# A change to a kernel

A Trainium2 kernel in raw Bass. Each change is traced through the code before it is run; then its result is given, and at the end why.

## The inputs

From the reference program:

~~~python
D_MODEL = 1024
BATCH = 1
SEQ = 512
DEPTH = 1
RET_HEADS = 4
RET_DK = 64
RET_DV = 128
RET_CHUNK = 128
DSA_HEADS = 8
DSA_KV_HEADS = 2
DSA_HD = 64
IDX_HEADS = 8
IDX_HD = 64
TOPK_MAX = 256
Q_BLOCK = 128
N_EXPERTS = 32
TOP_K = 4
D_EXPERT = D_MODEL
SWIGLU_LIMIT = 7.0
SWIGLU_ALPHA = 1.702
MOE_BLOCK = 128
EPS = 1e-6
RET_W = RET_HEADS * RET_DV
DSA_W = DSA_HEADS * DSA_HD
MIX_W = RET_W + DSA_W
IN_SPLITS = (RET_HEADS * RET_DK,
             RET_HEADS * RET_DK,
             RET_W,
             RET_W,
             DSA_HEADS * DSA_HD,
             DSA_KV_HEADS * DSA_HD,
             DSA_KV_HEADS * DSA_HD,
             IDX_HEADS * IDX_HD,
             IDX_HD,
             IDX_HEADS)
IN_COLS = sum(IN_SPLITS)
kernel_name = 'hybrid_retention_dsa_moe_layer'
_drawn_inputs = setup_inputs
def setup_inputs(seed: int = 0) -> dict:
    key = jax.random.key(seed)
    ks = jax.random.split(key, 16)
    f32 = jnp.float32
    def nrm(k, shape, scale):
        return jax.random.normal(k, shape, f32) * scale
    return {
        'x': nrm(ks[0], (BATCH, SEQ, D_MODEL), 1.0),
        'c': nrm(ks[1], (BATCH, D_MODEL), 1.0),
        'ada_w': nrm(ks[2], (DEPTH, D_MODEL, 6 * D_MODEL), 0.5 * D_MODEL ** -0.5),
        'ada_b': nrm(ks[3], (DEPTH, 6 * D_MODEL), 0.02),
        'norm1_g': 1.0 + nrm(ks[4], (DEPTH, D_MODEL), 0.02),
        'w_in': nrm(ks[5], (DEPTH, D_MODEL, IN_COLS), D_MODEL ** -0.5),
        'mix_scale': 1.0 + nrm(ks[6], (DEPTH, MIX_W), 0.02),
        'w_o': nrm(ks[7], (DEPTH, MIX_W, D_MODEL), MIX_W ** -0.5),
        'norm2_g': 1.0 + nrm(ks[8], (DEPTH, D_MODEL), 0.02),
        'router_w': nrm(ks[9], (DEPTH, D_MODEL, N_EXPERTS), D_MODEL ** -0.5),
        'router_b': nrm(ks[10], (DEPTH, N_EXPERTS), 0.01),
        'w_gu': nrm(ks[11], (DEPTH, N_EXPERTS, D_MODEL, 2 * D_EXPERT), D_MODEL ** -0.5),
        'b_gu': nrm(ks[12], (DEPTH, N_EXPERTS, 2 * D_EXPERT), 0.01),
        'w_down': nrm(ks[13], (DEPTH, N_EXPERTS, D_EXPERT, D_MODEL), D_EXPERT ** -0.5),
        'b_down': nrm(ks[14], (DEPTH, N_EXPERTS, D_MODEL), 0.01),
        'final_g': 1.0 + nrm(ks[15], (D_MODEL,), 0.02),
    }
def setup_inputs(seed=0):
    import zlib
    import numpy as np
    out = dict(_drawn_inputs(seed))
    spreads = {}
    factors = {'norm1_g': 3.105,
     'mix_scale': 6.937,
     'norm2_g': 11.527,
     'router_b': 21.462,
     'b_gu': 43.538,
     'b_down': 180.167,
     'final_g': 22.802}
    for name, (base, spread) in spreads.items():
        noise = np.random.default_rng([zlib.crc32(name.encode()), seed]).standard_normal(out[name].shape)
        drawn = base * np.exp(spread * noise) if base else spread * noise
        out[name] = __import__('jax').numpy.asarray(drawn.astype(out[name].dtype))
    for name, factor in factors.items():
        out[name] = (out[name] * factor).astype(out[name].dtype)
    return out
~~~

## The kernel

This version passes the check below. Parts that the changes do not touch are left out, as marked.

~~~python
import math
from contextlib import ExitStack
import numpy as np
import concourse.bass as bass
from concourse import mybir
ALU = mybir.AluOpType
ACT = mybir.ActivationFunctionType
AX = mybir.AxisListType
F32 = mybir.dt.float32
F32R = mybir.dt.float32r
BF16 = mybir.dt.bfloat16
I32 = mybir.dt.int32
U32 = mybir.dt.uint32
P = 128
D = 1024
S = 512
T = S // P
KD = D // P
EPS = 1e-6
RH, RDV = 4, 128
# ... lines 21 to 23 left out
E = 32
# ... lines 25 to 37 left out
SLOT = 2048
SLOTS = 6
SEQUENCE = "A" * 8 + "WWWBBBWBWBBW" + "BWBBW" * 2 + "BBWBWB" + "OOOO"
LOAD_A, LOAD_W, LOAD_B, LOAD_O = [[n for n, m in enumerate(SEQUENCE) if m == which] for which in "AWBO"]
# ... lines 42 to 44 left out
PARTS = 4
HALF = SLOT // 2
AHEAD = 4
# ... lines 48 to 57 left out
A_VT = A_AQ + 1
A_RQ = A_VT + 4
A_RK = A_RQ + 2
# ... lines 61 to 72 stand in the diff
PAIRS = [(q, 4 + (q ^ 1)) for q in range(4)]
STEPS = 4 * T
TURN_LAG, VALUE_LAG = 3, 5
# ... lines 76 to 78 left out
def build(nc, x, c, ada_w, ada_b, norm1_g, w_in, mix_scale, w_o, norm2_g, router_w, router_b,
# ... lines 80 to 84 left out
    xn2_dram = nc.dram_tensor("xn2_rows", (S, D), F32, kind="Internal").ap()
    g_dram = nc.dram_tensor("g_rows", (2, D), F32, kind="Internal").ap()
    sum_dram = nc.dram_tensor("sum_rows", (S + P, D), F32, kind="Internal").ap()
    gate_dram = nc.dram_tensor("gate_rows", (S * K, 1), F32, kind="Internal").ap()
    ctx = ExitStack()
    with ctx:
        def sb(name, shape, dt=F32):
            return ctx.enter_context(nc.sbuf_tensor(name, shape, dt))
        def sem(name):
            return ctx.enter_context(nc.semaphore(name))
# ... lines 95 to 100 stand in the diff
        area_at = nc.sbuf_base - 4 * AREA
        def view(at, *dims):
            n = int(np.prod(dims))
            assert at + n <= AREA, (at, dims)
            v = area[:, at:at + n]
            if len(dims) == 2:
                v = v.rearrange("p (a b) -> p a b", a=dims[0])
            if len(dims) == 3:
                v = v.rearrange("p (a b c) -> p a b c", a=dims[0], b=dims[1])
            return v
        iqT = view(0, 4, S)
# ... lines 112 to 124 left out
        RS_W = [S - P * m for m in range(T)]
        RS_AT = [sum(RS_W[:m]) for m in range(T)]
        rs = view(9760, 2, sum(RS_W))
        pr = view(9760, 4, 2, S)
        NEG_AT = [0, 128, 384, 768]
        neg = view(13856, 1280)
        rel = view(15136, 3, S)
        score = view(16672, 1152)
        SC_AT = [None, 0, 256, 640]
        work = view(17824, 512)
# ... lines 135 to 141 stand in the diff
        isq = view(4608, 2 * K, P)
        isl = view(5632, 2 * K, P)
        xg = view(16384, D)
        xgT = view(4608, KD, P)
        uc = view(11264, D)
        ys = view(12288, D)
        sg = view(13312, D)
        act = view(17408, D)
        g2_row = view(9216, D)
        fg_row = view(10240, D)
        b_raw = view(11264, 3 * D)
        b_part = view(14336, 3 * D // 2).bitcast(BF16)[0:96, :]
        ident = sb("ident", [P, P])
# ... lines 155 to 158 left out
        after = dist[:, P:2 * P]
# ... lines 160 to 165 left out
        vecT = sb("vecT", [P, 72])
# ... lines 167 to 170 left out
        modB = sb("modB", [P, 16])
        a1 = sb("a1", [P, KD])
        a2 = sb("a2", [P, KD])
        ss = sb("ss", [P, 16])
        rt = sb("rt", [P, 16])
        ri = sb("ri", [P, 16])
# ... lines 177 to 181 left out
        rb = sb("rb", [P, E])
# ... lines 183 to 200 left out
        prT = nc.alloc_sbuf_tensor_at("prT", [P, 4, T, S], F32, offset=-(-nc.sbuf_base // 32) * 32)
        e_hi = sb("e_hi", [P, PARTS, SLOT], F32R)
        e_lo_at = [nc.sbuf_base, nc.sbuf_base + 4 * SLOT, area_at, area_at + 4 * SLOT]
        e_lo = [nc.alloc_sbuf_tensor_at(f"e_lo{n}", [P, SLOT], F32R, offset=at) for n, at in enumerate(e_lo_at)]
        act_hi = nc.alloc_sbuf_tensor_at("act_hi", [P, KD, P], F32R, offset=area_at + 4 * 5632)
        act_lo = nc.alloc_sbuf_tensor_at("act_lo", [P, KD, P], F32R, offset=area_at + 4 * 6656)
# ... lines 207 to 213 stand in the diff
        x_hi = sb("x_hi", [P, KD, P], F32R)
        x_lo = sb("x_lo", [P, KD, P], F32R)
        g_vals, g_bias = ring[0:1, 4 * SLOT:5 * SLOT], ring[0:1, 5 * SLOT:6 * SLOT]
# ... lines 217 to 230 left out
        landed = [sem(f"landed{i}") for i in range(SLOTS)]
        raw_in = [sem(f"raw_in{i}") for i in range(SLOTS)]
        hi_ready, lo_ready, chunk_used = sem("hi_ready"), sem("lo_ready"), sem("chunk_used")
        xhi_ready, xlo_ready = sem("xhi_ready"), sem("xlo_ready")
# ... lines 235 to 241 stand in the diff
        csig_ready = sem("csig_ready")
        rms_root, rms_inv = sem("rms_root"), sem("rms_inv")
# ... lines 244 to 246 left out
        affine_ready = sem("affine_ready")
        rel_added, rgsig_ready = sem("rel_added"), sem("rgsig_ready")
        decay_raw, decay_ready = sem("decay_raw"), sem("decay_ready")
        g_bias_in, g_stored = sem("g_bias_in"), sem("g_stored")
        g1_in = sem("g1_in")
        ro_full, ro_taken, ro_summed, ret_ready = (sem("ro_full"), sem("ro_taken"), sem("ro_summed"),
                                                   sem("ret_ready"))
        scales_ready = sem("scales_ready")
# ... lines 255 to 261 stand in the diff
        places_ready, places_used = sem("places_ready"), sem("places_used")
        table_in, table_full = sem("table_in"), sem("table_full")
# ... lines 264 to 279 left out
        def slot(n):
            s = n % SLOTS
            return ring[:, s * SLOT:(s + 1) * SLOT]
# ... lines 283 to 304 left out
        def abank(j):
            return bank[j % 3]
        def hbank(k):
            return bank[1 + k % 7]
        def dbank(j):
            return bank[3] if j == D_RG + T - 1 else bank[4 + j % 3]
        class Opening:
# ... lines 312 to 315 left out
            def raw_slot(self, c):
                return (c + 4) % SLOTS
            def landed(self, c):
                s = self.raw_slot(c)
                return raw_in[s], 16 * ((self.n0 + c + 4) // SLOTS + (1 if s >= 4 else 0))
        class Later:
# ... lines 322 to 325 left out
            def raw_slot(self, c):
                return c % SLOTS
# ... lines 328 to 333 stand in the diff
        def half_cols(n):
            return slice((n % 2) * 512, (n % 2) * 512 + 512)
        block = ctx.enter_context(nc.Block())
        @block.sync
        def _(sp):
            sp.dma_start(cs[:], c.rearrange("o (p k) -> p (o k)", p=P)).then_inc(small_in, 16)
            sp.dma_start(vec_in[0:48, :], ada_b.rearrange("o (j p) -> (o j) p", p=P)).then_inc(small_in, 16)
            sp.dma_start(vec_in[48:56, :], norm1_g.rearrange("o (j p) -> (o j) p", p=P)).then_inc(small_in, 16)
            sp.dma_start(vec_in[56:64, :], norm2_g.rearrange("o (j p) -> (o j) p", p=P)).then_inc(small_in, 16)
            sp.dma_start(vec_in[64:72, :], mix_scale.rearrange("o (j p) -> (o j) p", p=P)).then_inc(small_in, 16)
            for t in range(T):
                sp.dma_start(xs[:, t, :], x[t * P:(t + 1) * P, :]).then_inc(x_in[t], 16)
            def load(n, dst, src):
                sp.dma_start(dst, src).then_inc(landed[n % SLOTS], 16)
# ... lines 348 to 351 left out
            def slot_free(n):
                which = SEQUENCE[n]
                if which == "A":
                    sp.wait_ge(ada_used, LOAD_A.index(n) + 1)
                elif which == "B":
                    k, half = divmod(LOAD_B.index(n), 2)
                    sp.wait_ge(rest_used[half], k + 1)
                elif which == "W":
                    sp.wait_ge(w_lo_ready, 2 * LOAD_W.index(n) + 2)
            def w_in_load(i, n):
                if i == 0:
                    d = wcols(n, 136)
                    sp.dma_start(d[:, :, 0:64], win[:, :, 2816:2880]).then_inc(key_in, 16)
                    sp.dma_start(d[:, :, 64:128], win[:, :, 2816:2880]).then_inc(key_in, 16)
                    load(n, d[:, :, 128:136], win[:, :, 2880:2888])
                elif i in (4, 5):
                    d = wcols(n)
                    for a in range(2):
                        for b in range(2):
# ... lines 371 to 373 left out
                            if (a, b) == (1, 1):
                                q.then_inc(landed[n % SLOTS], 16)
# ... lines 376 to 394 left out
            def gu_chunk(period, c, e):
                s = period.raw_slot(c)
                sp.dma_start(raw(s), w_gu[e, c * P:(c + 1) * P, :]).then_inc(raw_in[s], 16)
            def down_chunk(period, c, q, e):
                s = period.raw_slot(c)
                src = w_down[e, 2 * q * P:(2 * q + 2) * P, :].rearrange("(p k) n -> p k n", k=2)
                sp.dma_start(raw(s).rearrange("p (k n) -> p k n", k=2), src).then_inc(raw_in[s], 16)
            def raw_free(period, c):
                sp.wait_ge(lo_ready, period.at(c) - (SLOTS - 1))
            def opening(i, e):
                period = Opening(i)
# ... lines 406 to 415 stand in the diff
            def steady(i, e, e_before):
                period = Later(i)
# ... lines 418 to 432 left out
            sp.wait_ge(tables_ready, 1)
# ... lines 434 to 443 left out
            sp.wait_ge(all_scattered, 1)
            for t in range(T):
                sp.dma_start(xs[:, t, :], sum_dram[t * P:(t + 1) * P, :]).then_inc(y_in[t], 16)
            for n in range(2 * T):
                t, cols = n // 2, half_cols(n)
                sp.wait_ge(out_ready, n + 1)
                sp.dma_start(out[t * P:(t + 1) * P, cols], xs[:, t, cols]).then_inc(out_done, 16)
            sp.wait_ge(out_done, 16 * 2 * T)
        @block.gpsimd
        def _(pool):
# ... lines 454 to 479 left out
            for i, n in enumerate(B_POOL):
# ... lines 481 to 485 left out
                nc.gpsimd.tensor_tensor(o, slot(LOAD_B[n]), o, ALU.add).then_inc(rest_used[half], 1)
            pool.wait_ge(rest_used[0], KD)
            pool.wait_ge(rest_used[1], KD)
            pool.dma_start(g_bias[:, 0:D], ada_b[0:1, 2 * D:3 * D]).then_inc(g_bias_in, 16)
            pool.dma_start(g_bias[:, D:2 * D], ada_b[0:1, 5 * D:6 * D]).then_inc(g_bias_in, 16)
            pool.wait_ge(dve_taken, D_RG + T)
# ... lines 492 to 505 left out
            done(nc.gpsimd.iota(spare_row, pattern=[[0, 1]], base=S, channel_multiplier=1,
# ... lines 507 to 509 left out
            pool.wait_ge(dve_taken, D_GROW + 4)
            pool.dma_start(g_dram.rearrange("(o a) d -> o (a d)", o=1), g_vals).then_inc(g_stored, 16)
# ... lines 512 to 519 stand in the diff
                pool.dma_start(b_raw[32 * j:32 * j + 32, 0:2048], b_gu).then_inc(bias_in, 16)
                pool.dma_start(b_raw[32 * j:32 * j + 32, 2048:3072], b_down).then_inc(bias_in, 16)
            done(nc.gpsimd.memset(xg, 0.0))
            pool.dma_start(g2_row, g_dram[1].partition_broadcast(P)).then_inc(last_rows_in, 16)
            pool.dma_start(fg_row, final_g.partition_broadcast(P)).then_inc(last_rows_in, 16)
            for t in range(T):
                pool.wait_ge(xn2_ready, t + 1)
                pool.dma_start(xn2_dram[t * P:(t + 1) * P, :], xn2[:, t, :]).then_inc(xn2_stored, 16)
                pool.wait_ge(x2_ready, 2 * t + 2)
                pool.dma_start(sum_dram[t * P:(t + 1) * P, :], xs[:, t, :]).then_inc(sum_stored, 16)
            pool.dma_start(sum_dram[S:S + P, :], xs[:, 0, :]).then_inc(sum_stored, 16)
# ... lines 531 to 538 left out
            def choose_bias(sel, at, ready):
                pool.tensor_copy(sel[:], hot96[:, at].broadcast_to((96, P))).then_inc(ready, 1)
# ... lines 541 to 558 left out
            def store(i, before, now):
# ... lines 560 to 572 left out
                pool.indirect_dma_start(out=sum_dram,
                                        out_offset=bass.IndirectOffsetOnAxis(ap=aidx[:, 0:1], axis=0),
                                        in_=ys, in_offset=None, bounds_check=last_sum, oob_is_err=True,
                                        compute_op=ALU.add).then_inc(scattered, 16)
# ... lines 577 to 608 left out
        def _(a):
# ... lines 610 to 614 left out
            def copy(dst, src, scale=1.0):
                return nc.scalar.activation(dst, src, ACT.Copy, scale=scale)
            def affine(dst, src, scale, bias):
                return nc.scalar.activation(dst, src, ACT.Identity, scale=scale, bias=bias)
# ... lines 619 to 665 left out
            def take(j, dst, scale=1.0, src=None):
                a.wait_ge(act_full, j + 1)
                copy(dst, abank(j)[:] if src is None else src, scale).then_inc(act_taken, 1)
# ... lines 669 to 676 left out
            for n in range(3 * IH):
# ... lines 678 to 681 left out
                nc.scalar.activation(rel[:, n % 3, 0:(t + 1) * P], abank(A_SC + n)[:, 0:(t + 1) * P],
                                     ACT.Relu).then_inc(act_taken, 1)
# ... lines 684 to 703 left out
            def sigmoid_rg(t):
                a.wait_ge(dve_full, D_RG + t + 1)
                if t >= 2:
                    a.wait_ge(dve_taken, D_RG + t - 1)
                nc.scalar.activation(rel[:, t % 2, :], dbank(D_RG + t)[:], ACT.Sigmoid).then_inc(rgsig_ready, 1)
# ... lines 709 to 720 left out
            for h in range(RH):
# ... lines 722 to 726 left out
                copy(ro[:, :, h, :], b[:].rearrange("p (t e) -> p t e", t=T)).then_inc(ro_taken, 1)
# ... lines 728 to 734 left out
            def turned(i):
                q, t = divmod(i, T)
                a.wait_ge(turned_full, 2 * i + 1)
                if q >= 2:
                    a.wait_ge(values_full, q - 1)
                copy(prT[:, 2 * (q % 2), 0:t + 1, t * P:(t + 1) * P],
                     bank[4][:, 0:(t + 1) * P].rearrange("p (m n) -> p m n", n=P)).then_inc(turned_even, 1)
            def values_out(half):
# ... lines 743 to 753 stand in the diff
                if i < STEPS:
                    probs(i)
# ... lines 756 to 790 stand in the diff
                    a.wait_ge(chunk_used, period.at(c) - (PARTS - 1))
                copy(e_hi[:, c % PARTS, :], raw(period.raw_slot(c))).then_inc(hi_ready, 1)
            def x_parts(i):
                for half in range(2):
                    a.wait_ge(xt_full, i * 2 + (half + 1))
                    for q in range(4):
                        k = 4 * half + q
                        last = affine(xgT[:, k, :], bank[6 + half][:, q * P:(q + 1) * P], a2[:, k:k + 1],
                                      modB[:, k:k + 1])
                    last.then_inc(xt_taken, 1)
                    a.wait_ge(xt_taken, i * 2 + (half + 1))
                    copy(x_hi[:, 4 * half:4 * half + 4, :], xgT[:, 4 * half:4 * half + 4, :]).then_inc(xhi_ready, 1)
# ... lines 803 to 857 left out
        def _(pe):
            def free(j):
                if j >= 3:
                    pe.wait_ge(act_taken, j - 2)
            def dfree(j):
                if j >= 3 and j != D_RG + T - 1:
                    pe.wait_ge(dve_taken, j - 2)
            def have(n):
                pe.wait_ge(landed[n % SLOTS], 16 * (n // SLOTS + 1))
            pe.wait_ge(consts_ready, 1)
            pe.wait_ge(small_in, 16 * 5)
            pe.transpose(abank(A_VEC)[:, 0:72], vec_in, ident[0:72, 0:72]).then_inc(act_full, 1)
# ... lines 870 to 882 left out
            def exact(o, left_hi, left_lo, right_hi, right_lo, first, last):
                pe.matmul(o, left_hi, right_hi, start=first, stop=False)
                pe.matmul(o, left_hi, right_lo, start=False, stop=False)
                return pe.matmul(o, left_lo, right_hi, start=False, stop=last)
# ... lines 887 to 927 left out
            def by_token(o, h, t):
                pair, rows = slice(h % AHEAD, h % AHEAD + 2), slice(t * P, (t + 1) * P)
# ... lines 930 to 934 left out
            for c in range(2):
                pe.wait_ge(w_lo_ready, 16 + 2 * c + 2)
                for t in range(T):
                    mm = by_token(dbank(D_RG + t)[:, 256 * c:256 * c + 256], 16 + 2 * c, t)
                    if c == 1:
                        mm.then_inc(dve_full, 1)
                if c == 0:
                    mm.then_inc(rg_half, 1)
            for c in range(2):
                pe.wait_ge(w_lo_ready, 20 + 2 * c + 2)
                for t in range(T):
                    j = A_RV + c * T + t
                    free(j)
                    by_token(abank(j)[:, 0:256], 20 + 2 * c, t).then_inc(act_full, 1)
# ... lines 949 to 954 left out
            for n, at in enumerate((0, 512, 3072, 3584)):
                j = D_GROW + n
                dfree(j)
                pe.matmul(dbank(j)[0:1, :], ones[:, 0:1], acc[:, at:at + 512], start=True,
                          stop=True).then_inc(dve_full, 1)
            pe.wait_ge(act_taken, A_RV + 2 * T)
            for h in range(RH):
                lo = HD * (h % 2)
                for m in range(T):
                    j = D_RS + h * T + m
                    dfree(j)
                    pe.matmul(dbank(j)[:, 0:RS_W[m]], rkT[lo:lo + HD, h // 2, m * P:(m + 1) * P],
                              rqT[lo:lo + HD, h // 2, m * P:S], start=True, stop=True).then_inc(dve_full, 1)
# ... lines 968 to 970 left out
                elif h == 1:
                    pe.wait_ge(affine_ready, 2)
                pe.wait_ge(dve_taken, D_RS + h * T + T)
# ... lines 974 to 988 left out
            def turn_probs(i):
                t = i % T
                for b, taken in enumerate((turned_even, turned_odd)):
# ... lines 992 to 994 left out
                    for m in range(t + 1):
                        mm = pe.transpose(bank[4 + b][:, m * P:(m + 1) * P], pr[:, i % 4, b, m * P:(m + 1) * P],
                                          ident[:])
                    mm.then_inc(turned_full, 1)
            def values(q):
# ... lines 1000 to 1006 stand in the diff
                        mm = pe.matmul(bank[6 + b][at:at + HD, m * P:S], av[:, m, b * HD:(b + 1) * HD],
                                       prT[:, 2 * (q % 2) + b, m, m * P:S], start=(m == 0), stop=(m == T - 1))
# ... lines 1009 to 1015 stand in the diff
            pe.wait_ge(act_taken, A_RV + 2 * T)
            pe.wait_ge(ro_taken, RH)
            pe.wait_ge(dve_taken, D_RS + T * RH)
            for i in range(STEPS + VALUE_LAG):
                if i < STEPS:
                    logits(i)
                if i == STEPS:
                    pe.wait_ge(logits_taken, 2 * STEPS)
                    pe.wait_ge(ret_ready, T * RH)
                    for k in range(RH):
                        turn_retention(k)
                if TURN_LAG <= i < STEPS + TURN_LAG:
# ... lines 1028 to 1065 stand in the diff
                pe.wait_ge(hot_ready, t + 1)
                j = D_[f"c{t}"]
                dfree(j)
                for u in range(t + 1):
                    mm = pe.matmul(dbank(j)[:, 0:E], after if u == t else ones[:], hot32[:, u, :],
                                   start=(u == 0), stop=(u == t))
                mm.then_inc(dve_full, 1)
            def places(t):
                pe.wait_ge(places_ready, t + 1)
                for k in range(K):
                    n = (t % 2) * K + k
                    mm = pe.matmul(bank[7][:, 0:P], isl[:, n, :], isq[:, n, :], start=(t == 0 and k == 0),
# ... lines 1078 to 1083 stand in the diff
            turn_rows(0)
            mixed(2, 0)
            mixed(2, 1)
# ... lines 1087 to 1104 left out
            pe.transpose(bank[1][:, 0:P], tabT, ident[:]).then_inc(table_full, 1)
# ... lines 1106 to 1124 left out
            def gate_up(period):
# ... lines 1126 to 1134 left out
                for c in range(GU):
                    pe.wait_ge(lo_ready, period.at(c) + 1)
                    for b in range(4):
                        cols = slice(b * 512, b * 512 + 512)
# ... lines 1139 to 1143 left out
            def down(period, c0):
# ... lines 1145 to 1152 left out
                for n in range(DN):
                    c = c0 + n
                    pe.wait_ge(lo_ready, period.at(c) + 1)
                    for k in range(2):
                        kk = 2 * n + k
                        for q in range(2):
                            cols = slice(k * D + q * 512, k * D + q * 512 + 512)
# ... lines 1160 to 1206 left out
        def _(v):
# ... lines 1208 to 1212 left out
            tt, ts, stt = nc.vector.tensor_tensor, nc.vector.tensor_scalar, nc.vector.scalar_tensor_tensor
# ... lines 1214 to 1258 left out
            for n in range(3 * IH):
# ... lines 1260 to 1263 left out
                stt(out=o, in0=rel[:, n % 3, 0:w], scalar=iw[:, t, h:h + 1],
                    in1=future[:, S - w:S] if h == 0 else o, op0=ALU.mult, op1=ALU.add).then_inc(rel_added, 1)
                v.wait_ge(rel_added, n + 1)
            def lo(period, c):
                v.wait_ge(hi_ready, period.at(c) + 1)
                tt(e_lo[c % PARTS][:], raw(period.raw_slot(c)), e_hi[:, c % PARTS, :].bitcast(F32),
                   ALU.subtract).then_inc(lo_ready, 1)
            def x_rest(i):
                for half in range(2):
                    v.wait_ge(xhi_ready, i * 2 + (half + 1))
                    at = slice(4 * half, 4 * half + 4)
                    tt(x_lo[:, at, :], xgT[:, at, :], x_hi[:, at, :].bitcast(F32), ALU.subtract).then_inc(xlo_ready, 1)
            def act_rest(i):
                for half in range(2):
                    v.wait_ge(ahi_ready, i * 2 + (half - 1))
                    at = slice(4 * half, 4 * half + 4)
                    tt(act_lo[:, at, :], bank[6 + half].rearrange("p (k n) -> p k n", k=4),
                       act_hi[:, at, :].bitcast(F32), ALU.subtract).then_inc(alo_ready, 1)
# ... lines 1282 to 1296 left out
            for t in range(T):
                v.wait_ge(rgsig_ready, t + 1)
                tt(rgs[:, t, :], dbank(D_RG + t)[:], rel[:, t % 2, :], ALU.mult).then_inc(dve_taken, 1)
            v.wait_ge(mod_full, 2)
            done(tt(modB[:], bank[7][:, 0:16], vecT[:, 24:40], ALU.add))
            stt(out=a2[:], in0=modB[:, 8:16], scalar=1.0, in1=vecT[:, 56:64], op0=ALU.add,
                op1=ALU.mult).then_inc(affine_ready, 1)
            v.wait_ge(g_bias_in, 32)
            for n in range(4):
                j = D_GROW + n
                v.wait_ge(dve_full, j + 1)
                tt(g_vals[:, n * 512:(n + 1) * 512], dbank(j)[0:1, :], g_bias[:, n * 512:(n + 1) * 512],
                   ALU.add).then_inc(dve_taken, 1)
            v.wait_ge(decay_ready, RH)
            for h in range(RH):
                if h >= 2:
                    v.wait_ge(ro_full, h - 1)
                for m in range(T):
                    j = D_RS + h * T + m
                    v.wait_ge(dve_full, j + 1)
                    tt(rs[:, h % 2, RS_AT[m]:RS_AT[m] + RS_W[m]], dbank(j)[:, 0:RS_W[m]],
                       decay[:, h, 0:RS_W[m]], ALU.mult).then_inc(dve_taken, 1)
# ... lines 1319 to 1330 left out
            def normalised(i):
# ... lines 1332 to 1335 left out
                for b in range(2):
                    p = pr[:, i % 4, b, 0:w]
                    ts(p, p, pinv[:, i % 4, b:b + 1], None, ALU.mult).then_inc(norm_ready, 1)
            def turned(i):
                q, t = divmod(i, T)
                v.wait_ge(turned_full, 2 * i + 2)
                if q >= 2:
                    v.wait_ge(values_full, q - 1)
# ... lines 1344 to 1349 stand in the diff
                    biased(i)
                if i == RET_FROM:
                    v.wait_ge(ro_summed, 1)
                    done(nc.vector.reciprocal(ri[:], rt[:]))
                for r in range(2 * (i - RET_FROM), 2 * (i - RET_FROM) + 2):
                    if 0 <= r < T * RH:
                        o = rgs[:, r // RH, (r % RH) * P:(r % RH + 1) * P]
                        stt(out=o, in0=ro[:, r // RH, r % RH, :], scalar=ri[:, r:r + 1], in1=o,
                            op0=ALU.mult, op1=ALU.mult).then_inc(ret_ready, 1)
                if 1 <= i < STEPS + 1:
# ... lines 1360 to 1365 stand in the diff
                o = xs[:, t, q * 512:(q + 1) * 512]
                v.wait_ge(dve_full, j + 1)
                tt(tmp, dbank(j)[:], g_row[:, q * 512:(q + 1) * 512], ALU.mult).then_inc(dve_taken, 1)
                v.wait_ge(dve_taken, j + 1)
                tt(o, o, tmp, ALU.add).then_inc(x2_ready, 1)
                v.wait_ge(x2_ready, 2 * t + q + 1)
            def inverse(t):
                v.wait_ge(rms_root, 2 + t)
                nc.vector.reciprocal(ri[:, t:t + 1], rt[:, t:t + 1]).then_inc(rms_inv, 1)
# ... lines 1375 to 1381 stand in the diff
                done(nc.vector.tensor_copy(idxf[:, t * K:(t + 1) * K], idx8[:, t, 0:K]))
                o = hot[:, t * K:(t + 1) * K, :]
                done(tt(o, iota_p[:, 0:E].unsqueeze(1).broadcast_to((P, K, E)),
                        idxf[:, t * K:(t + 1) * K].unsqueeze(2).broadcast_to((P, K, E)), ALU.is_equal))
                nc.vector.tensor_reduce(hot32[:, t, :], o.rearrange("p k e -> p e k"), AX.X,
                                        ALU.add).then_inc(hot_ready, 1)
            def place(t):
                c4 = slice(t * K, (t + 1) * K)
                j = D_[f"c{t}"]
                v.wait_ge(dve_full, j + 1)
                tt(hotC, hot[:, c4, :], dbank(j)[:, 0:E].unsqueeze(1).broadcast_to((P, K, E)),
                   ALU.mult).then_inc(dve_taken, 1)
                v.wait_ge(dve_taken, j + 1)
# ... lines 1395 to 1408 left out
                for k in range(K):
                    n = t * K + k
                    last = ts(isl[:, at + k, :], iota_p, rank[:, n:n + 1], tok4[:, n:n + 1], ALU.is_equal, ALU.mult)
                last.then_inc(places_ready, 1)
            def bias_parts():
                v.wait_ge(bias_in, 16 * 6)
                done(ts(b_raw[0:96, 1024:2048], b_raw[0:96, 1024:2048], 1.0, None, ALU.add))
                done(nc.vector.tensor_copy(b_part, b_raw[0:96, :]))
                done(tt(b_raw[0:96, :], b_raw[0:96, :], b_part, ALU.subtract))
                done(nc.vector.tensor_copy(b_part[32:64, :], b_raw[32:64, :]))
                done(nc.vector.tensor_copy(b_part[64:96, :], b_raw[64:96, :]))
# ... lines 1420 to 1425 stand in the diff
            residual(1, 1)
            inverse(1)
# ... lines 1428 to 1464 left out
            ts(sel16[:], iota_p[:, 0:16], pos[:, 0:1], flag[:, 0:1], ALU.is_equal, ALU.mult).then_inc(table_in, 1)
            tt(dgate[:], top8[:, :, 0:K], top8[:, :, 0:1].broadcast_to((P, T, K)), ALU.subtract).then_inc(gate_diff, 1)
# ... lines 1467 to 1479 left out
            tt(gates[:], gates[:], ri[:, 0:T].unsqueeze(2).broadcast_to((P, T, K)), ALU.mult).then_inc(gates_ready, 1)
# ... lines 1481 to 1484 left out
            def swiglu(i):
                v.wait_ge(up_ready, i + 1)
                v.wait_ge(glu_ready, i + 1)
                stt(out=act, in0=sg, scalar=GLU_TOP, in1=uc, op0=ALU.min, op1=ALU.mult).then_inc(act_ready, 1)
            def rows_out(i, full):
# ... lines 1490 to 1493 left out
                stt(out=ys, in0=banks[:, 2048:3072], scalar=gate, in1=g2_row, op0=ALU.mult,
                    op1=ALU.mult).then_inc(y_ready, 1)
# ... lines 1496 to 1561 left out
~~~

## The check

Each version is built for the chip and then run in the instruction-level simulator with its race detector on. The run must end, and the outputs must be finite and agree with the reference within bounds. A version can fail by a data race, a semaphore race, a deadlock, NaN or inf, wrong values, a read of memory that it has not written, or a refusal by the build. The simulator fills memory that was never written with NaN and refuses most reads of bytes that still belong to an earlier tile.

## Change 1, to the kernel above

~~~diff
--- before.py
+++ after.py
@@ -61,12 +61,14 @@
 A_RV = A_RK + 2
 A_MIX = A_RV + 2 * T
 A_H2 = A_MIX + RH
+NOT_TAKEN = RH
 D_RG = 0
 D_GROW = D_RG + T
 D_RS = D_GROW + 4
 D_WO = D_RS + T * RH
-AFTER_MIX = [f"o{t}{q}" for t in range(T - 1) for q in range(2)] + ["l0", "o30", "c0", "l1", "o31"]
+AFTER_MIX = ["o00", "rb"] + [f"o{t}{q}" for t in range(T - 1) for q in range(2)][1:] + ["l0", "o30", "c0", "l1", "o31"]
 AFTER_MIX += ["c1", "l2", "l3", "c2", "c3"]
+MIX_ORDER = [0, 1, 2, 3, 4, 6, 5, 7]
 D_ = {name: D_WO + n for n, name in enumerate(AFTER_MIX)}
 W_HALVES = 24
 B_POOL = [n for n in range(2 * KD) if n % 2 or n >= 12]
@@ -95,6 +97,7 @@
         banks = ctx.enter_context(nc.psum_tensor("bank", [P, 4096], F32))
         bank = [banks[:, 512 * i:512 * i + 512] for i in range(8)]
         ring = sb("ring", [P, SLOTS * SLOT])
+        ring_r = nc.alloc_sbuf_tensor_at("ring_r", [P, SLOTS * SLOT], F32R, offset=nc.sbuf_base - 4 * SLOTS * SLOT)
         xs = sb("xs", [P, T, D])
         AREA = 18440
         area = sb("area", [P, AREA])
@@ -135,7 +138,8 @@
         decay = view(15136, RH, S)
         sq = view(17184, 512)
         g_row = view(17408, D)
-        tmp = view(7168, 512)
+        tmp = view(15872, 512)
+        x2T = view(6656, 2, KD * P).rearrange("p b (k n) -> p b k n", k=KD)
         xn2 = view(0, T, D)
         rw = view(4096, KD, E)
         lgt = view(4352, T, E)
@@ -207,7 +211,9 @@
         with ExitStack() as first:
             h_lo = first.enter_context(nc.sbuf_tensor("h_lo", [P, KD, S], F32R))
             h_hi = first.enter_context(nc.sbuf_tensor("h_hi", [P, KD, S], F32R))
+        mix_lo = nc.alloc_sbuf_tensor_at("mix_lo", [P, KD, S], F32R, offset=-(-nc.sbuf_base // 32) * 32)
         ring_more = sb("ring_more", [P, 2 * SLOT])
+        mix_hi = nc.alloc_sbuf_tensor_at("mix_hi", [P, KD, S], F32R, offset=-(-nc.sbuf_base // 32) * 32)
         with ExitStack() as second:
             hT = second.enter_context(nc.sbuf_tensor("hT", [P, KD, S], F32))
             ro = hT[:, 0:4, :].rearrange("p t (h e) -> p t h e", h=RH)
@@ -235,7 +241,9 @@
         ada_used = sem("ada_used")
         rest_scaled, rest_used = sem("rest_scaled"), [sem("rest_used_even"), sem("rest_used_odd")]
         w_hi_ready, w_lo_ready, rg_half = sem("w_hi_ready"), sem("w_lo_ready"), sem("rg_half")
-        wo_used = sem("wo_used")
+        wo_used, wo_hi_ready, wo_lo_ready = sem("wo_used"), sem("wo_hi_ready"), sem("wo_lo_ready")
+        mix_hi_ready, mix_lo_ready = sem("mix_hi_ready"), sem("mix_lo_ready")
+        rw_ready = sem("rw_ready")
         act_full, act_taken = sem("act_full"), sem("act_taken")
         dve_full, dve_taken = sem("dve_full"), sem("dve_taken")
         dve_step, act_step, pool_step = sem("dve_step"), sem("act_step"), sem("pool_step")
@@ -255,7 +263,7 @@
         logits_full, logits_taken, prob_ready = sem("logits_full"), sem("logits_taken"), sem("prob_ready")
         inv_ready, norm_ready, turned_full = sem("inv_ready"), sem("norm_ready"), sem("turned_full")
         turned_even, turned_odd = sem("turned_even"), sem("turned_odd")
-        values_full, values_taken = sem("values_full"), sem("values_taken")
+        values_full = sem("values_full")
         x2_ready, xn2_ready, xn2_stored = sem("x2_ready"), sem("xn2_ready"), sem("xn2_stored")
         router_in = sem("router_in")
         hot_ready = sem("hot_ready")
@@ -328,6 +336,8 @@
             def landed(self, c):
                 s = c % SLOTS
                 return raw_in[s], self.i * 32 + 16 * (c // SLOTS + (1 if s >= 4 else 0))
+        wo_hi = [ring_r[:, 4 * SLOT:5 * SLOT], ring_r[:, 5 * SLOT:6 * SLOT], e_hi[:, 0, :], e_hi[:, 1, :]]
+        wo_lo = [ring_r[:, n * SLOT:(n + 1) * SLOT] for n in range(4)]
         def rows_of(t):
             rows = ring[:, t * K * D:(t + 1) * K * D] if t < T - 1 else ring_more[:]
             return rows.rearrange("p (k d) -> p k d", k=K)
@@ -406,10 +416,8 @@
                 for c in range(GU):
                     if i > 0 or c >= SLOTS:
                         raw_free(period, c)
-                    elif c == 0:
-                        sp.wait_ge(g_stored, 16)
-                    elif 2 <= c < 5:
-                        sp.wait_ge(wo_used, c - 1)
+                    elif c < 5:
+                        sp.wait_ge(wo_used, (1, 2, 1, 2, 3)[c])
                     elif c == 5:
                         sp.wait_ge(dve_full, D_["o31"] + 1)
                     gu_chunk(period, c, e)
@@ -512,8 +520,7 @@
             pool.wait_ge(g_stored, 16)
             pool.wait_ge(ro_taken, RH)
             pool.dma_start(g_row, g_dram[0].partition_broadcast(P)).then_inc(g1_in, 16)
-            pool.wait_ge(act_taken, A_MIX + RH)
-            pool.wait_ge(values_taken, 4)
+            pool.wait_ge(mix_lo_ready, KD)
             pool.dma_start(rw, router_w.rearrange("(k p) e -> p k e", p=P)).then_inc(router_in, 16)
             pool.dma_start(rb[:], router_b[0].partition_broadcast(P)).then_inc(router_in, 16)
             for j in range(3):
@@ -743,11 +750,21 @@
                 a.wait_ge(values_full, 2 * half + 2)
                 for n in range(2):
                     k = 4 + 2 * n + half
-                    copy(hT[:, k, :], bank[6 + n][:], vecT[:, 64 + k:65 + k]).then_inc(values_taken, 1)
+                    copy(mix_hi[:, k, :], bank[6 + n][:], vecT[:, 64 + k:65 + k]).then_inc(mix_hi_ready, 1)
             def retention_out(k):
                 j = A_MIX + k
                 a.wait_ge(act_full, j + 1)
-                copy(hT[:, k, :], abank(j)[:], vecT[:, 64 + k:65 + k]).then_inc(act_taken, 1)
+                copy(mix_hi[:, k, :], abank(j)[:], vecT[:, 64 + k:65 + k]).then_inc(mix_hi_ready, 1)
+            def wo_hi_part(n):
+                r = LOAD_O[n]
+                a.wait_ge(landed[r % SLOTS], 16 * (r // SLOTS + 1))
+                if n == 0:
+                    a.wait_ge(g_stored, 16)
+                if n == 2:
+                    a.wait_ge(values_full, 3)
+                copy(wo_hi[n], slot(r)).then_inc(wo_hi_ready, 1)
+            wo_hi_part(0)
+            wo_hi_part(1)
             for i in range(STEPS + VALUE_LAG):
                 if i == RET_FROM - 2:
                     nc.scalar.activation(rt[:], ss[:], ACT.Sqrt, scale=1.0 / RDV, bias=epsc[:]).then_inc(ro_summed, 1)
@@ -756,35 +773,42 @@
                 if i == STEPS:
                     for k in range(RH):
                         retention_out(k)
+                if i == STEPS + 2:
+                    wo_hi_part(2)
+                    wo_hi_part(3)
                 if TURN_LAG <= i < STEPS + TURN_LAG:
                     turned(i - TURN_LAG)
                 if i - VALUE_LAG == 2 * T:
                     values_out(0)
             values_out(1)
-            def normal(t):
+            def root(t):
                 a.wait_ge(x2_ready, 2 * t + 2)
                 done(nc.scalar.activation(xn2[:, t, :], xs[:, t, :], ACT.Square, accum_out=ss[:, t:t + 1]))
                 nc.scalar.activation(rt[:, t:t + 1], ss[:, t:t + 1], ACT.Sqrt, scale=1.0 / D,
                                      bias=epsc[:]).then_inc(rms_root, 1)
+            def normal(t):
                 a.wait_ge(rms_inv, 2 + t)
                 copy(xn2[:, t, :], xs[:, t, :], ri[:, t:t + 1]).then_inc(xn2_ready, 1)
-            def h2(t):
+            def turned_rows_out(t):
+                if t >= 2:
+                    a.wait_ge(dve_full, D_[f"l{t - 2}"] + 1)
                 for half in range(2):
                     j = A_H2 + 2 * t + half
                     a.wait_ge(act_full, j + 1)
-                    for q in range(4):
-                        k = 4 * half + q
-                        last = affine(hT[:, k, t * P:(t + 1) * P], abank(j)[:, q * P:(q + 1) * P], a2[:, k:k + 1],
-                                      modB[:, k:k + 1])
-                    last.then_inc(act_taken, 1)
+                    copy(x2T[:, t % 2, 4 * half:4 * half + 4, :],
+                         abank(j)[:].rearrange("p (k n) -> p k n", k=4)).then_inc(act_taken, 1)
+            root(0)
             normal(0)
+            turned_rows_out(0)
+            root(1)
             normal(1)
-            h2(0)
-            h2(1)
+            turned_rows_out(1)
+            root(2)
             normal(2)
-            h2(2)
+            turned_rows_out(2)
+            root(3)
+            turned_rows_out(3)
             normal(3)
-            h2(3)
             def hi(period, c):
                 a.wait_ge(*period.landed(c))
                 if period.i is not first or c >= PARTS:
@@ -1000,7 +1024,8 @@
                 pe.wait_ge(turned_even, T * q + T)
                 pe.wait_ge(turned_odd, T * q + T)
                 if q == 2:
-                    pe.wait_ge(values_taken, 2)
+                    pe.wait_ge(mix_hi_ready, 2)
+                    pe.wait_ge(mix_lo_ready, 2)
                 for m in range(T):
                     for b, h in enumerate(PAIRS[q]):
                         at = HD * (h % 2)
@@ -1009,7 +1034,9 @@
                 mm.then_inc(values_full, 1)
             def turn_retention(k):
                 j = A_MIX + k
-                free(j)
+                if k == RH - 1:
+                    pe.wait_ge(mix_hi_ready, 3)
+                    pe.wait_ge(mix_lo_ready, 3)
                 for t in range(T):
                     mm = pe.transpose(abank(j)[:, t * P:(t + 1) * P], rgs[:, t, k * P:(k + 1) * P], ident[:])
                 mm.then_inc(act_full, 1)
@@ -1028,38 +1055,46 @@
                     turn_probs(i - TURN_LAG)
                 if i >= VALUE_LAG and (i - VALUE_LAG) % T == T - 1:
                     values((i - VALUE_LAG) // T)
-            pe.wait_ge(act_taken, A_MIX + RH)
-            pe.wait_ge(values_taken, 4)
             def mixed(t, q):
                 j = D_[f"o{t}{q}"]
                 dfree(j)
-                for k in range(KD):
-                    n = LOAD_O[k // 2]
-                    if (t, q) == (0, 0) and k % 2 == 0:
-                        have(n)
-                    w = slot(n).rearrange("p (k n) -> p k n", k=2)
-                    mm = pe.matmul(dbank(j)[:], hT[:, k, t * P:(t + 1) * P], w[:, k % 2, q * 512:(q + 1) * 512],
-                                   start=(k == 0), stop=(k == KD - 1))
-                    if (t, q) == (T - 1, 1) and k % 2 == 1 and k < KD - 1:
+                for n, k in enumerate(MIX_ORDER):
+                    if (t, q) == (0, 0):
+                        pe.wait_ge(mix_lo_ready, (6, 6, 6, 6, 6, 6, 8, 8)[n])
+                        pe.wait_ge(wo_lo_ready, k // 2 + 1)
+                    rows, cols = slice(t * P, (t + 1) * P), slice((k % 2) * D + q * 512, (k % 2) * D + q * 512 + 512)
+                    mm = exact(dbank(j)[:], mix_hi[:, k, rows], mix_lo[:, k, rows], wo_hi[k // 2][:, cols],
+                               wo_lo[k // 2][:, cols], n == 0, n == KD - 1)
+                    if (t, q) == (T - 1, 1) and k in (1, 3, 5):
                         mm.then_inc(wo_used, 1)
                 mm.then_inc(dve_full, 1)
+            def router_bias():
+                pe.wait_ge(router_in, 32)
+                pe.wait_ge(affine_ready, 2)
+                j = D_["rb"]
+                dfree(j)
+                for k in range(KD):
+                    mm = pe.matmul(dbank(j)[:, 0:E], modB[:, k:k + 1].broadcast_to((P, P)), rw[:, k, :],
+                                   start=(k == 0), stop=(k == KD - 1))
+                mm.then_inc(dve_full, 1)
             def turn_rows(t):
-                pe.wait_ge(xn2_ready, t + 1)
+                pe.wait_ge(x2_ready, 2 * t + 2)
                 for half in range(2):
                     j = A_H2 + 2 * t + half
-                    free(j)
+                    if j >= A_H2 + 3:
+                        pe.wait_ge(act_taken, j - 2 - NOT_TAKEN)
                     for q in range(4):
                         at = (4 * half + q) * P
-                        mm = pe.transpose(abank(j)[:, q * P:(q + 1) * P], xn2[:, t, at:at + P], ident[:])
+                        mm = pe.transpose(abank(j)[:, q * P:(q + 1) * P], xs[:, t, at:at + P], ident[:])
                     mm.then_inc(act_full, 1)
             def router_logits(t):
-                pe.wait_ge(act_taken, A_H2 + 2 * t + 2)
+                pe.wait_ge(act_taken, A_H2 - NOT_TAKEN + 2 * t + 2)
                 if t == 0:
-                    pe.wait_ge(router_in, 32)
+                    pe.wait_ge(rw_ready, 2)
                 j = D_[f"l{t}"]
                 dfree(j)
                 for k in range(KD):
-                    mm = pe.matmul(dbank(j)[:, 0:E], hT[:, k, t * P:(t + 1) * P], rw[:, k, :],
+                    mm = pe.matmul(dbank(j)[:, 0:E], x2T[:, t % 2, k, :], rw[:, k, :],
                                    start=(k == 0), stop=(k == KD - 1))
                 mm.then_inc(dve_full, 1)
             def counts(t):
@@ -1078,6 +1113,7 @@
                                    stop=(t == T - 1 and k == K - 1))
                 mm.then_inc(places_used, 1)
             mixed(0, 0)
+            router_bias()
             mixed(0, 1)
             mixed(1, 0)
             mixed(1, 1)
@@ -1344,6 +1380,15 @@
                 nc.vector.tensor_copy(prT[:, 2 * (q % 2) + 1, 0:t + 1, t * P:(t + 1) * P],
                                       bank[5][:, 0:(t + 1) * P].rearrange("p (m n) -> p m n",
                                                                           n=P)).then_inc(turned_odd, 1)
+            def wo_lo_part(n):
+                v.wait_ge(wo_hi_ready, n + 1)
+                tt(wo_lo[n], slot(LOAD_O[n]), wo_hi[n].bitcast(F32), ALU.subtract).then_inc(wo_lo_ready, 1)
+            def mix_rest(n, k, src):
+                v.wait_ge(mix_hi_ready, n + 1)
+                stt(out=mix_lo[:, k, :], in0=src, scalar=vecT[:, 64 + k:65 + k], in1=mix_hi[:, k, :].bitcast(F32),
+                    op0=ALU.mult, op1=ALU.subtract).then_inc(mix_lo_ready, 1)
+            wo_lo_part(0)
+            wo_lo_part(1)
             v.wait_ge(ro_full, RH)
             for i in range(STEPS + TURN_LAG):
                 if i < STEPS:
@@ -1360,6 +1405,15 @@
                     normalised(i - 1)
                 if i >= TURN_LAG:
                     turned(i - TURN_LAG)
+                if i - VALUE_LAG == 2 * T:
+                    mix_rest(0, 4, bank[6][:])
+                    mix_rest(1, 6, bank[7][:])
+            for k in range(RH):
+                mix_rest(2 + k, k, abank(A_MIX + k)[:])
+            wo_lo_part(2)
+            wo_lo_part(3)
+            mix_rest(6, 5, bank[6][:])
+            mix_rest(7, 7, bank[7][:])
             v.wait_ge(g1_in, 16)
             def residual(t, q):
                 j = D_[f"o{t}{q}"]
@@ -1375,7 +1429,8 @@
             def choose(t):
                 j = D_[f"l{t}"]
                 v.wait_ge(dve_full, j + 1)
-                tt(lgt[:, t, :], dbank(j)[:, 0:E], rb[:], ALU.add).then_inc(dve_taken, 1)
+                stt(out=lgt[:, t, :], in0=dbank(j)[:, 0:E], scalar=ri[:, t:t + 1], in1=rb[:], op0=ALU.mult,
+                    op1=ALU.add).then_inc(dve_taken, 1)
                 v.wait_ge(dve_taken, j + 1)
                 done(nc.vector.max(top8[:, t, :], lgt[:, t, :]))
                 done(nc.vector.max_index(idx8[:, t, :], top8[:, t, :], lgt[:, t, :]))
@@ -1420,6 +1475,11 @@
                 done(tt(b_raw[64:96, :], b_raw[64:96, :], b_part[64:96, :], ALU.subtract))
                 nc.vector.tensor_copy(b_part[64:96, :], b_raw[64:96, :]).then_inc(bias_ready, 1)
             residual(0, 0)
+            j = D_["rb"]
+            v.wait_ge(dve_full, j + 1)
+            tt(rb[:], rb[:], dbank(j)[:, 0:E], ALU.add).then_inc(dve_taken, 1)
+            v.wait_ge(dve_taken, j + 1)
+            tt(rw, rw, a2[:].unsqueeze(2).broadcast_to((P, KD, E)), ALU.mult).then_inc(rw_ready, 2)
             residual(0, 1)
             inverse(0)
             residual(1, 0)
~~~

### Trace

1. The hunks in order:
 - Constants: `NOT_TAKEN`; `AFTER_MIX` gains "rb" after "o00"; `MIX_ORDER`.
 - `ring_r`: an F32R alias of `ring`.
 - `tmp` moves to area 15872; new `x2T` at 6656..8704.
 - `mix_lo` on the base where `ring_more` starts; `mix_hi` on the base of `hT`.
 - Semaphores: `wo_hi_ready`, `wo_lo_ready`, `mix_hi_ready`, `mix_lo_ready`, `rw_ready` added; `values_taken` removed.
 - `wo_hi` in ring slots 4, 5 and `e_hi` parts 0, 1; `wo_lo` in ring slots 0..3.
 - SP: the opening chunks wait on `wo_used`.
 - Pool: the `rw`/`rb` loads wait for `mix_lo_ready` 8.
 - ACT: outputs go to `mix_hi`, `wo_hi_part` is added, the norm is split into `root` and `normal`, and `x2T` copies replace `h2`.
 - PE: `values(2)` and `turn_retention(3)` get new waits; `mixed` uses `exact`; `router_bias` is new; `turn_rows` reads `xs`.
 - DVE: `wo_lo_part`, `mix_rest`, new logits arithmetic, scaling of `rw`.

2. Area views. `tmp` covers 15872..16384; `b_part` ends at 14336 + 1536 = 15872 and `xg` starts at 16384, so both neighbours just touch. `decay` (15136..17184) contains `tmp`, but DVE read it for D_RS earlier, and PE waits for the `dve_taken` of those reads before `mixed(0, 0)`, whose `dve_full` DVE awaits before it writes `tmp`. `x2T` starts at 6656, where `isl` (5632 + 1024) ends, and finishes at 8704, below `g2_row` at 9216. `act_lo` also sits at 6656, but it is first written in the expert phase, after the logits. No overlap in time is shown.

3. Weight slots. The sequence has 8 + 12 + 10 + 6 + 4 = 40 entries, so `LOAD_O` is 36..39, in slots 0..3. `wo_lo[n]` therefore rewrites `slot(LOAD_O[n])` in place, element for element, after `wo_hi_ready` n+1. Does `wo_hi[0]` in slot 4 overwrite `g_vals` before it is stored? `a.wait_ge(g_stored, 16)` closes that, and `wo_hi[1]` follows on the same ACT stream after that wait, with `g_bias` already consumed by the stored sums.

4. `wo_hi[2]` and `wo_hi[3]` are `e_hi` parts 0 and 1, the bytes of `prT[:, 0]` and `prT[:, 1]`, used for q = 0 and 2. ACT waits `values_full` 3, the end of `values(2)`. That protects the reads; whether that count arrives is taken up in step 12.

5. SP reuse. `mixed(3,1)` increments `wo_used` after k = 1, 3, 5. Chunk 0 (slot 4, `wo_hi[0]`) waits 1; chunk 1 (slot 5, `wo_hi[1]`) waits 2; chunks 2, 3, 4 (slots 0, 1, 2) wait 1, 2, 3; chunk 5 (slot 3) waits for o31. In `MIX_ORDER` k = 4 precedes k = 5, so count 3 covers slot 2. Closed.

6. Start of the attention loop. ACT runs `wo_hi_part(0)` and `(1)` before the loop and DVE runs `wo_lo_part(0)` and `(1)`. `g_stored` depends on `dve_taken` D_GROW+4, which DVE gives before its D_RS work, so these four calls do not wait on later DVE work.

7. Banks of the retention turns. `abank(j)` is `bank[j % 3]`, so A_MIX+3 shares a bank with A_MIX+0. The old `free(j)` waited for the ACT copy only. The new code for k == 3 is:
 `pe.wait_ge(mix_hi_ready, 3)` and `pe.wait_ge(mix_lo_ready, 3)`.
 Can both be met at the point where PE asks? The first increments of `mix_hi_ready` in ACT order are two from `values_out(0)` at i = 13 (i - 5 == 8), then one per `retention_out(k)` at i = 16. `retention_out(0)` needs only the bank filled by `turn_retention(0)`, which PE has issued. So count 3 for hi arrives.

8. The only `mix_lo_ready` increments are in `mix_rest`. DVE calls `mix_rest(0, ...)` and `mix_rest(1, ...)` inside its loop at `i - VALUE_LAG == 2 * T`, i = 13. Those need `mix_hi_ready` 1 and 2, hence `values_full` 2. `values(1)` runs on PE when (i - 5) = 7, i = 12, so both are available. The total is 2.
 The third increment is `mix_rest(2 + k, k, ...)` with k = 0. It is at the indentation of the loop header, so it comes after all of `for i in range(STEPS + TURN_LAG)`, i = 0..18.

9. What DVE needs to leave that loop. `if i >= TURN_LAG: turned(i - TURN_LAG)`, and DVE `turned(i)` has `v.wait_ge(turned_full, 2 * i + 2)`. At loop i = 16 it runs `turned(13)` and needs `turned_full` 28. At i = 18 it runs `turned(15)` and needs 32. These waits come before the third `mix_lo_ready` increment.

10. What PE has done by then. PE calls `turn_probs(i - TURN_LAG)`, two increments each. After loop i = 15 it has run `turn_probs(0..12)`, 13 × 2 = 26. At i = 16 the body first takes `if i == STEPS:`, waits `logits_taken` 32 and `ret_ready` 16, and calls `turn_retention(0..3)`. Only below that block does `turn_probs(13)` stand, which would give 27 and 28.
 The earlier waits can be met: `logits_taken` and `ret_ready` are as in the starting kernel, and DVE at i = 16 stops at `turned(13)` exactly as it did there. PE turns k = 0, 1, 2 and reaches k = 3.

11. Does anything let either side past? PE stops at `mix_lo_ready` >= 3 with the value 2. DVE stops at `turned_full` >= 28 with the value 26. PE's wait stands ahead of `turn_probs(13)` in its own stream. DVE's wait stands ahead of `mix_rest(2, 0, ...)`. The Trainium skill says each engine has its own instruction stream and that engines meet only through semaphores, so no other path supplies either increment. ACT cannot help: after `retention_out(0..2)` it waits in `retention_out(3)` for the turn PE never issues, and it has no increment of either semaphore. This is a closed two-engine cycle on every schedule.

12. The other new wait pair, in `values(2)`, asks only for 2 and 2, which step 8 supplies at i = 13; alone it would pass. At PE i = 16 it stands after the blocked turn, so `values_full` 3 of step 4 never comes either.

13. Remaining places, briefly. `mixed` needs `mix_lo_ready` 6 then 8 in the order k = 0, 1, 2, 3, 4, 6, then 5, 7; the DVE order (4, 6, 0..3, 5, 7) matches. `act_taken` is lower by RH = 4, and `NOT_TAKEN` corrects both `turn_rows` and `router_logits`. "rb" is second in `AFTER_MIX`, and PE and DVE both handle it between o00 and o01. `router_bias` reads `rw` before the scaling: DVE scales it only after `dve_full` for "rb". The logits identity ri·(x2·(a2·rw)) + (rb + modB·rw) is the former affine result. None of these is reached before the cycle.

14. Weighing. The certain fault, and the first met, is in the attention loop at PE i = 16: `turn_retention(3)` waits for a DVE subtraction queued behind transposes that PE issues only afterwards. The slot reuse and arithmetic checked elsewhere gave no earlier failure. The forecast is a deadlock, with PE held at `mix_lo_ready` 3 and DVE at `turned_full` 28.

Verdict before the run: it deadlocks (chance of passing: 2 in 100).

### Result

The version deadlocked.

~~~text
DeadlockException: Deadlock detected!
simulate(): machine quiescent with 14 timeline(s) still parked — deadlock:
  Core 0: PE waits for DVE, DVE waits for PE.
  The program has branches, so an instruction said to be still to come may never run.
  Core 0: PE is stuck at I-3032 (Matmult, kernel.py:1041): mix_lo_ready (Sem138) is 2 and must be >= 3. DVE I-5010 (TensorScalarPtr, kernel.py:1388) would add 1, but comes 6 instructions after I-5001, where DVE is stuck; 5 more instructions would add to it.
  Core 0: DVE is stuck at I-5001 (EventSemaphore, just before kernel.py:1380): turned_full (Sem173) is 26 and must be >= 28. PE I-3039 (Matmult, kernel.py:1020) would add 1, but comes 6 instructions after I-3032, where PE is stuck; 5 more instructions would add to it.
  Core 0: ACT is stuck at I-1343 (Activation, kernel.py:623): act_full (Sem140) is 62 and must be >= 63. PE I-3035 (Matmult, kernel.py:1041) would add 1, but comes 3 instructions after I-3032, where PE is stuck; 8 more instructions would add to it.
  Core 0: SP is stuck a
~~~

## Trying a fix

Steps 8 to 11 found it: the third `mix_lo_ready` (2, needs 3) is line 1388's `mix_rest(2, 0, ...)`, behind `turned(13)`, stuck at `turned_full` 26 of 28. A repair must run the retention remainders before `turned(13)`; PE's wait stays, because it protects the shared bank.

~~~diff
--- before.py
+++ after.py
@@ -1404,4 +1404,7 @@
                 if 1 <= i < STEPS + 1:
                     normalised(i - 1)
+                if i == STEPS:
+                    for k in range(RH):
+                        mix_rest(2 + k, k, abank(A_MIX + k)[:])
                 if i >= TURN_LAG:
                     turned(i - TURN_LAG)
@@ -1409,6 +1412,4 @@
                     mix_rest(0, 4, bank[6][:])
                     mix_rest(1, 6, bank[7][:])
-            for k in range(RH):
-                mix_rest(2 + k, k, abank(A_MIX + k)[:])
             wo_lo_part(2)
             wo_lo_part(3)
~~~

At i = 16 ACT runs `retention_out` before its own `turned(13)`, so DVE gets `mix_hi_ready` 3, gives `mix_lo_ready` 3, and PE turns k = 3 and goes on to `turn_probs(13)`. The order of the eight remainders, and so every count, is unchanged. The bytes of `mix_lo` are already in use from i = 13. The main risk is a later fault hidden so far, in the router part or in left-out lines, for instance `ri` read in `choose(3)`. Chance of passing: 80 in 100.

The patched version passed the check.

The pass confirms that PE, DVE and ACT get through the retention turns with both guards on the bank in place, and that the rest of the change passes the check; nothing was run on a chip. The patch cures the fault. The try's "must run the retention remainders" was too strict: with the order on PE and ACT kept, only the k = 0 remainder had to precede `turned(13)`; with all four there, DVE's copies of turned probabilities from `turned(13)` on can no longer overlap the retention copies.

## Why change 1 failed

The rule follows from the code and the message: a wait cannot be met by an increment that its engine reaches only after a wait on the waiter's own later instructions. The starting kernel had `free(j)` here, met by ACT's copies alone, so DVE owed nothing. A chip would hang too: the Trainium skill's overview gives each engine its own stream, joined only by semaphores, and its hang guide lists unsatisfiable waits as a cause. That is not run.

The trace in hindsight. The forecast was right, and steps 8 to 11 decided it. Step 10 leaned on left-out lines for `logits_taken` and `ret_ready`; the message settles this, since PE is stuck at a retention transpose, past both waits. The patched version leaves the slot reuse, the `tmp` and `x2T` views and the router arithmetic of steps 2 to 5 and 13 unchanged and passes, so those doubts close for the simulator only.

To carry over. When a change makes a wait depend on another engine, find the exact increment in that engine's stream and list every wait before it. If one of those waits needs, directly or through a third engine, something the first engine issues only after its own wait, the kernel deadlocks.
